# A change to a kernel

A Trainium2 kernel in raw Bass. Each change is traced through the code before it is run; then its result is given, and at the end why.

## The inputs

From the reference program:

~~~python
D_MODEL = 1024
BATCH = 1
SEQ = 256
DEPTH = 2
N_MEM = 256
D_MIX = D_MODEL
CONV_HEADS = 4
CONV_DIM = D_MIX // 4
CONV_WIDTH = 3
REC_HEADS = 4
REC_DIM = D_MIX // 2
REC_HEAD_DIM = REC_DIM // REC_HEADS
REC_EXPAND = 128
REC_FDIM = REC_HEADS * REC_EXPAND
CHUNK = 64
POOL_DIM = D_MIX - CONV_DIM - REC_DIM
POOL_WINDOWS = (2, 4, 8, 16)
POOL_GROUP = POOL_DIM // len(POOL_WINDOWS)
D_IN = 3 * CONV_DIM + 2 * REC_FDIM + 2 * REC_DIM + POOL_DIM
CA_HEADS = 4
CA_HEAD_DIM = D_MODEL // CA_HEADS
D_FF = 2816
ALPHA = (2.0 * DEPTH) ** 0.25
BETA = (8.0 * DEPTH) ** -0.25
LN_EPS = 1e-5
RMS_EPS = 1e-6
DEPTH_2 = 1
PLE_DIM = 256
LRU_WIDTH = D_MODEL
LRU_BLOCKS = 8
LRU_BLOCK = LRU_WIDTH // LRU_BLOCKS
CONV_WIDTH_2 = 4
LRU_C = 8.0
LRU_A_MIN = 0.9
LRU_A_MAX = 0.999
GLA_HEADS = 4
GLA_DK = D_MODEL // 2 // GLA_HEADS
GLA_DV = D_MODEL // GLA_HEADS
GLA_RANK = 16
GLA_TAU = 16.0
GLA_CHUNK = 64
N_EXPERTS = 32
TOP_K = 4
D_FF_2 = D_MODEL
SWIGLU_LIMIT = 7.0
SWIGLU_ALPHA = 1.702
def setup_inputs(seed=0):
    out = dict(first_inputs(seed))
    for name, value in second_inputs(seed + 1).items():
        if name != "x":
            out[name + "_2"] = value
    return out
def setup_inputs(seed=0):
    import zlib
    import numpy as np
    out = dict(_drawn_inputs(seed))
    spreads = {}
    factors = {'rec_norm_g': 4.74,
     'pool_scale': 3.691,
     'ln2_g_2': 8.66,
     'ln2_b_2': 8.146,
     'w_ple_gate_2': 23.656,
     'b_ple_gate_2': 200.0,
     'p_2': 5.97,
     'w_ple_2': 5.932}
    for name, (base, spread) in spreads.items():
        noise = np.random.default_rng([zlib.crc32(name.encode()), seed]).standard_normal(out[name].shape)
        drawn = base * np.exp(spread * noise) if base else spread * noise
        out[name] = __import__('jax').numpy.asarray(drawn.astype(out[name].dtype))
    for name, factor in factors.items():
        out[name] = (out[name] * factor).astype(out[name].dtype)
    return out
~~~

## The kernel

This version passes the check below. Parts that the changes do not touch are left out, as marked.

~~~python
from contextlib import ExitStack, contextmanager
import numpy as np
import concourse.bass as bass
from concourse import mybir
F32 = mybir.dt.float32
U8 = mybir.dt.uint8
ALU = mybir.AluOpType
ACT = mybir.ActivationFunctionType
AX = mybir.AxisListType
P = 128
T = 256
TT = T // P
D = 1024
DT = D // P
LAYERS = 2
FF = 2816
CH = 256
NCH = FF // CH
RING = 12
SLOT = 2048
ALPHA = (2.0 * LAYERS) ** 0.25
ALPHA2 = 2.0 ** 0.25
LN_EPS = 1e-5
HEADS = 4
LEVELS = 9
EXPERTS = 32
TOPK = 4
LIMIT = 7.0
SIG_ALPHA = 1.702
COLS1 = [("ln_g", 64), ("ln_b", 64)]
COLS2 = [("rec_lb", 8), ("rec_norm_g", 8), ("conv_w", 12), ("pool_scale", 4), ("conv_w_2", 32),
         ("conv_b_2", 8), ("lru_b_r_2", 8), ("lru_b_i_2", 8), ("lru_lambda_2", 8),
         ("gla_b_gate_2", 4), ("gla_norm_g_2", 2)]
COLS3 = [("ln1_g_2", 8), ("ln1_b_2", 8), ("ln2_g_2", 8), ("ln2_b_2", 8)]
Q, K, PR, SU, FQ, FK, AA, AX_, V, Y = 0, 1024, 2048, 3072, 4096, 5120, 6144, 7168, 7680, 9728
MEMT, KT, VM, CC, UP = 11776, 13824, 15872, 17920, 18432
PU, SA, SB, PM, TC = 8704, 18948, 19492, 20036, 20548
XC, XA, R, IG, TH = 11776, 13824, 13824, 15904, 17952
WORK = 20804
class Book:
    def __init__(self):
        self.place, self.per = {}, {}
        self.old_place, self.old_per = None, None
        self.slots = {}
        self.iters = {}
    def turn(self):
        self.old_place, self.old_per = self.place, self.per
        self.place, self.per = {}, {}
class Line:
    def __init__(self, book, sem, key, unit=1):
        self.book, self.sem, self.key, self.unit = book, sem, key, unit
        self.n, self.loops = 0, []
    def add(self, name):
        self.n += 1
        assert (self.key, name) not in self.book.place, (self.key, name)
        self.book.place[self.key, name] = (self.n, tuple(self.loops))
        return self.sem
    def at(self, name, plus=0, **iters):
        if self.book.old_place is None:
            return 1
        n, loops = self.book.old_place[self.key, name]
        v = plus + n
        for loop in loops:
            per = self.book.old_per[self.key, loop]
            it = iters[loop] if loop in iters else self.book.iters[loop]
            if per and not (isinstance(it, int) and it == 0):
                v = v + it * per
        return v * self.unit
@contextmanager
def counted(book, eng, name, n, lines):
    start = [ln.n for ln in lines]
    for ln in lines:
        ln.loops.append(name)
    with eng.Fori(0, n) as it:
        book.iters[name] = it
        yield it
    del book.iters[name]
    for ln, s in zip(lines, start):
        ln.loops.pop()
        ln.book.per[ln.key, name] = ln.n - s
        ln.n = s + (ln.n - s) * n
def program(nc, book, a):
    book.iters = {}
    with ExitStack() as ctx:
        def sb(name, shape, dt=F32):
            return ctx.enter_context(nc.sbuf_tensor(name, shape, dt))
        def line(name, unit=1):
            return Line(book, ctx.enter_context(nc.semaphore(name)), name, unit)
        ring = sb("ring", [P, RING, SLOT])
        h = sb("h", [P, TT, D])
        hn = sb("hn", [P, TT, D])
        hT = sb("hT", [P, DT, T])
        work = sb("work", [P, WORK])
        ident = sb("ident", [P, P])
        ones = sb("ones", [P, P])
# ... lines 96 to 102 left out
        mv = sb("mv", [P, TT, 2])
        rstd = sb("rstd", [P, TT])
        small = sb("small", [P, 64])
        taps = sb("taps", [P, 6])
        epsc = sb("epsc", [P, 3])
        smax = sb("smax", [P, HEADS, TT])
        ssum = sb("ssum", [P, HEADS, TT])
        brout = sb("brout", [1, 32])
        ps = ctx.enter_context(nc.psum_tensor("ps", [P, 8, 512], F32))
        loaded = [line(f"loaded{s}", 16) for s in range(RING)]
        used = [line(f"used{s}") for s in range(RING)]
        emptied = [line(f"emptied{b}") for b in range(8)]
        pe_full = line("pe_full")
        act_done = line("act_done")
        dve_done = line("dve_done")
        pool_done = line("pool_done")
        h_ready = line("h_ready")
        first = line("first_loads", 16)
        prm = line("param_loads", 16)
        out_done = line("out_done", 16)
        passed = ctx.enter_context(nc.semaphore("passed"))
        slot_of = book.slots
        def w(off, size, shape=None, **kw):
            v = work[:, off:off + size]
            return v.rearrange(shape, **kw) if shape else v
# ... lines 128 to 148 left out
        def key(tag, what, c):
            return (tag, what, c)
        def obank(tag, j):
            return (2, 3)[j] if tag == "r" else (2, 3, 4, 5)[j]
        def slot_used(eng, name, plus=0, **iters):
            s = slot_of[name]
            eng.wait_ge(used[s].sem, used[s].at(name, plus + 1, **iters))
        def plain(eng):
            eng.sem_inc(passed, 1)
        block = ctx.enter_context(nc.Block())
        @block.sync
        def _(sp):
            def once(dst, src):
                sp.dma_start(dst, src).then_inc(first.add(first.n), 16)
# ... lines 163 to 169 left out
            def load(name, src, shape, part=P, **kw):
                s = pos[0] % RING
                pos[0] += 1
                used[s].add(name)
                loaded[s].add(name)
                slot_of[name] = s
                n = 1
                for x in src.shape[1:]:
                    n *= x
                dst = ring[0:part, s, 0:n]
                if shape:
                    dst = dst.rearrange(shape, **kw)
                sp.wait_ge(used[s].sem, used[s].at(name))
                plain(sp)
                sp.dma_start(dst, src).then_inc(loaded[s].sem, 16)
            def align():
                pos[0] = -(-pos[0] // RING) * RING
            def columns(wt, c0):
                return wt.rearrange("(k p) n -> p k n", p=P)[:, :, c0:c0 + CH]
            def rows(wt, k0, n=2):
                return wt.rearrange("(k p) n -> p k n", p=P)[:, k0:k0 + n, :]
            def ln_params(name, g, b, i):
                s = pos[0] % RING
                pos[0] += 1
                used[s].add(name)
                loaded[s].add(name + ("g",))
                loaded[s].add(name)
                slot_of[name] = s
                sp.wait_ge(used[s].sem, used[s].at(name))
                plain(sp)
                for half, x in enumerate((g, b)):
                    sp.dma_start(ring[:, s, half * D:half * D + D],
                                 x[bass.ds(i, 1) if not isinstance(i, int) else slice(i, i + 1), :]
                                 .to_broadcast([P, D])).then_inc(loaded[s].sem, 16)
# ... lines 204 to 221 left out
                def wl(nm):
                    return a[nm].rearrange("l (k p) n -> p l k n", p=P)
# ... lines 224 to 228 left out
                def win_cols(name, c0):
                    load(name, win[:, L, :, c0:c0 + CH], "p (k n) -> p k n", k=DT)
                def full_cols(name, nm, c0):
                    load(name, wl(nm)[:, L, :, c0:c0 + CH], "p (k n) -> p k n", k=DT)
                def full_rows(name, nm, k0):
                    load(name, wl(nm)[:, L, k0:k0 + 2, :], "p (k n) -> p k n", k=2)
# ... lines 235 to 258 left out
            def cols2(name, c0):
                load(name, columns(win2, c0), "p (k n) -> p k n", k=DT)
# ... lines 261 to 284 left out
            ln_params(("lnp", "A"), a["ln1_g_2"], a["ln1_b_2"], 0)
            load("router", a["w_router_2"].rearrange("a (k p) n -> p (a k) n", p=P), "p (k n) -> p k n", k=DT)
            load("tri", a["c_tri"], None)
            load("bup", a["b_up_2"].rearrange("a e (j n) -> (a e j) n", n=P)
                 .rearrange("(b p) n -> p b n", p=P), "p (b n) -> p b n", b=4)
            load("bdown", a["b_down_2"].rearrange("a e n -> (a e) n"), None, part=32)
            align()
            wup = a["w_up_2"].rearrange("a e (k p) n -> p (a e) k n", p=P)
            wdn = a["w_down_2"].rearrange("a e (k p) n -> p (a e) k n", p=P)
            with counted(book, sp, "e", EXPERTS, loaded + used) as e:
                for what, j in (("g", 0), ("u", 0), ("g", 1), ("u", 1), ("d", 0), ("g", 2), ("u", 2),
                                ("d", 1), ("g", 3), ("u", 3), ("d", 2), ("d", 3)):
                    if what == "d":
                        load(("moe", what, j), wdn[:, e, 2 * j:2 * j + 2, :], "p (k n) -> p k n", k=2)
                    else:
# ... lines 300 to 309 left out
        def _(pe):
            for s in range(RING):
                pe.sem_inc(used[s].sem, 1)
            for b in range(8):
                pe.sem_inc(emptied[b].sem, 1)
            def open_bank(b, name):
                emptied[b].add(name)
                pe.wait_ge(emptied[b].sem, emptied[b].at(name))
            def arrived(name, plus=0):
                s = slot_of[name]
                pe.wait_ge(loaded[s].sem, loaded[s].at(name, plus))
                return s
            def by_columns(name, bank, x, key_=None):
                open_bank(bank, name)
                s = arrived(name)
                for pt in range(2):
                    for k in range(DT):
                        mm = pe.matmul(ps[:, bank, pt * T:pt * T + T],
                                       ring[:, s, k * CH + pt * P:k * CH + pt * P + P], x[:, k, :],
                                       start=(k == 0), stop=(k == DT - 1))
                mm.then_inc(used[s].sem, 1)
            def by_rows(name, lhs, is_first, is_last, plus=0):
                s = arrived(name, plus)
                for kk in range(2):
                    for t in range(TT):
                        for half in range(2):
                            mm = pe.matmul(ps[:, 4 + 2 * t + half, :], lhs(kk, t),
                                           ring[:, s, kk * D + half * 512:kk * D + half * 512 + 512],
                                           start=(is_first and kk == 0), stop=(is_last and kk == 1))
                mm.then_inc(used[s].sem, 1)
            def open_acc(name):
                for b in range(4, 8):
                    open_bank(b, name)
# ... lines 343 to 354 left out
                    pe.wait_ge(emptied[j].sem, emptied[j].at(("T", tag), 1))
            def after_ln(tag):
                def ready(t):
                    pe.wait_ge(dve_done.sem, dve_done.at(("hn", tag, t)))
                transposes(tag, hn, ready)
            def ffn(tag):
                def gate_up(c):
                    by_columns(key(tag, "gate", c), 2 * (c % 2), hT)
                    by_columns(key(tag, "up", c), 2 * (c % 2) + 1, hT)
                def down(c, i=None):
                    b = 2 * (c % 2) + 1
                    pe.wait_ge(emptied[b].sem, emptied[b].at(key(tag, "up", c), 1 if i is None else i * 2 + 1))
                    hid = w(FK + 512 * (c % 2) + 0, 512)
                    by_rows(key(tag, "down", c), lambda kk, t: hid[:, kk * T + t * P:kk * T + t * P + P],
                            c == 0, c == NCH - 1, 0 if i is None else i)
# ... lines 370 to 387 left out
                pe.wait_ge(loaded[s].sem, loaded[s].at(key(tag, "down", c), **{"c" + tag: 1}))
# ... lines 389 to 632 left out
            for b in range(4):
                mm = pe.transpose(ps[:, 1, b * P:b * P + P], ring[:, s, b * P:b * P + P], ident[:])
            mm.then_inc(used[s].sem, 1)
            open_bank(2, "gT")
            pe.wait_ge(dve_done.sem, dve_done.at("gates"))
            for t in range(TT):
                mm = pe.transpose(ps[0:32, 2, t * P:t * P + P], work[:, GATES + t * 32:GATES + t * 32 + 32], ident[:])
            mm.then_inc(pe_full.add("gT"), 1)
            pe.wait_ge(emptied[2].sem, emptied[2].at("gT", 1))
            open_acc("bd")
            s = arrived("bdown")
            for t in range(TT):
                for half in range(2):
                    mm = pe.matmul(ps[:, 4 + 2 * t + half, :], work[0:32, GT + t * P:GT + t * P + P],
                                   ring[0:32, s, half * 512:half * 512 + 512], start=True, stop=True)
            mm.then_inc(used[s].sem, 1)
            with counted(book, pe, "e", EXPERTS, emptied + [pe_full]) as e:
                def gate_up(j):
                    by_columns(("moe", "g", j), 2 * (j % 2), hT)
                    by_columns(("moe", "u", j), 2 * (j % 2) + 1, hT)
                def down(j):
                    pe.wait_ge(dve_done.sem, dve_done.at(("act", j)))
                    by_rows(("moe", "d", j), lambda kk, t: work[:, ACTT + (2 * j + kk) * T + t * P:ACTT + (2 * j + kk) * T + t * P + P],
                            j == 0, j == 3)
                gate_up(0)
                gate_up(1)
                open_acc("moe")
                down(0)
                gate_up(2)
                down(1)
                gate_up(3)
                down(2)
                down(3)
            open_bank(0, "ptok")
            s = arrived("ptok")
            for t in range(TT):
                for kt in range(2):
                    mm = pe.transpose(ps[:, 0, kt * T + t * P:kt * T + t * P + P],
                                      ring[:, s, t * 256 + kt * P:t * 256 + kt * P + P], ident[:])
            mm.then_inc(used[s].sem, 1)
            pe.wait_ge(emptied[0].sem, emptied[0].at("ptok", 1))
            after_ln("B")
# ... lines 675 to 694 left out
        def _(act):
            def done(ins, name):
                ins.then_inc(act_done.add(name), 1)
            def mine(name):
                act.wait_ge(act_done.sem, act_done.at(name))
            def copy_out(name, bank, dst, full):
                full()
                nc.scalar.copy(dst, ps[:, bank, :]).then_inc(emptied[bank].sem, 1)
            def pe_group(name):
                act.wait_ge(pe_full.sem, pe_full.at(name))
# ... lines 705 to 726 left out
            def ln(tag, gname, i):
                act.wait_ge(dve_done.sem, dve_done.at(("var", tag)))
                done(nc.scalar.activation(rstd[:], mv[:, :, 1], ACT.Sqrt, bias=epsc[:, 0:1]), ("std", tag))
                evac_T(tag, gname, i, hT)
# ... lines 731 to 807 left out
                def q_copy(j):
                    copy_out(None, 2 + j % 2, work[:, Q + 512 * j:Q + 512 * j + 512], lambda: slot_used(act, f"cq{j}"))
# ... lines 810 to 818 left out
                def p_copy(hd):
                    copy_out(None, 2, w(FK + 512 * (hd % 2), 512), lambda: pe_group(("pT", hd)))
# ... lines 821 to 924 left out
            slot_used(act, "bup")
            nc.scalar.copy(w(BUP, 512), ps[:, 1, :]).then_inc(emptied[1].sem, 1)
            pe_group("gT")
            nc.scalar.copy(work[0:32, GT:GT + T], ps[0:32, 2, 0:T]).then_inc(emptied[2].sem, 1)
            with counted(book, act, "e", EXPERTS, [act_done]) as e:
                for j in range(4):
                    act.wait_ge(emptied[2 * (j % 2)].sem, emptied[2 * (j % 2)].at(("moe", "g", j), 1))
                    done(nc.scalar.activation(work[:, SG + 512 * (j % 2):SG + 512 * (j % 2) + 512],
                                              work[:, GH + 512 * (j % 2):GH + 512 * (j % 2) + 512],
                                              ACT.Sigmoid, scale=SIG_ALPHA), ("sg", j))
            slot_used(act, "ptok")
            nc.scalar.copy(w(FQ, 512), ps[:, 0, :]).then_inc(emptied[0].sem, 1)
            ln("B", ("ln2_g_2", "ln2_b_2"), 0)
            slot_used(act, "pg3")
            act.wait_ge(h_ready.sem, h_ready.at(("h", "B")))
            for b in range(4, 8):
                t, half = (b - 4) // 2, b % 2
# ... lines 942 to 948 left out
        @block.vector
        def _(dve):
            v = nc.vector
            def done(ins, name):
                ins.then_inc(dve_done.add(name), 1)
            def link(ins):
                name = ("link", dve_done.n, tuple(dve_done.loops))
                ins.then_inc(dve_done.add(name), 1)
                dve.wait_ge(dve_done.sem, dve_done.at(name))
            def mine(name):
                dve.wait_ge(dve_done.sem, dve_done.at(name))
            def pe_group(name):
                dve.wait_ge(pe_full.sem, pe_full.at(name))
            def bank_empty(b, name, **iters):
                dve.wait_ge(emptied[b].sem, emptied[b].at(name, 1, **iters))
            def evac_T(tag, gname=None, i=None, dst=None):
                pe_group(("T", tag))
# ... lines 966 to 974 left out
            def ln(tag, gname, i, alpha, full, banked=True):
                full()
                dve.wait_ge(h_ready.sem, h_ready.at(("h", tag), -1))
                for t in range(TT):
                    for half in range(2):
                        c = slice(half * 512, half * 512 + 512)
                        src = ps[:, 4 + 2 * t + half, :] if banked else \
                            work[:, MACC + t * D + half * 512:MACC + t * D + half * 512 + 512]
                        ins = v.scalar_tensor_tensor(out=hn[:, t, c], in0=h[:, t, c], scalar=alpha, in1=src,
                                                     op0=ALU.mult, op1=ALU.add)
                        if banked:
                            ins.then_inc(emptied[4 + 2 * t + half].sem, 1)
                        else:
                            done(ins, ("x", tag, t, half))
                for t in range(TT):
                    for half in range(2):
                        if banked:
                            bank_empty(4 + 2 * t + half, acc_name(tag))
                        else:
                            mine(("x", tag, t, half))
                        ins = v.bn_stats(stat[:, t, half, :], hn[:, t, half * 512:half * 512 + 512])
                    done(ins, ("stats", tag, t))
                for t in range(TT):
                    mine(("stats", tag, t))
                    plain(dve)
                    ins = v.bn_aggr(mv[:, t, :], stat[:, t, :, :].rearrange("p a b -> p (a b)"))
                done(ins, ("var", tag))
                dve.wait_ge(act_done.sem, act_done.at(("std", tag)))
                link(v.reciprocal(rstd[:], rstd[:]))
                for t in range(TT):
                    done(v.tensor_scalar(hn[:, t, :], hn[:, t, :], mv[:, t, 0:1], rstd[:, t:t + 1],
                                         ALU.subtract, ALU.mult), ("hn", tag, t))
                evac_T(tag, gname, i, hT)
            def acc_name(tag):
                return {0: ("f1", "acc"), 1: "wo", 2: "co", 3: ("f2", "acc"), "A": "w2o"}[tag]
# ... lines 1010 to 1049 left out
                dve.wait_ge(emptied[6].sem, emptied[6].at(("A", tag, 8, 0), 1))
# ... lines 1051 to 1179 left out
            dve.wait_ge(act_done.sem, act_done.at("mult"))
# ... lines 1181 to 1231 left out
            s = slot_of["tri"]
            dve.wait_ge(loaded[s].sem, loaded[s].at("tri"))
            for t in range(TT):
                li = lg[:, t:t + 1, :].broadcast_to([P, 32, 32])
# ... lines 1236 to 1239 left out
                link(v.tensor_tensor(eq, li, lj, ALU.is_equal))
                link(v.tensor_tensor(w(CMP + 1024, 1024), w(CMP + 1024, 1024), ring[:, s, 0:1024], ALU.mult))
                link(v.tensor_tensor(w(CMP, 1024), w(CMP, 1024), w(CMP + 1024, 1024), ALU.add))
                link(v.tensor_reduce(work[:, RANK + 32 * t:RANK + 32 * t + 32], gt, AX.X, ALU.add))
            link(v.tensor_scalar(w(RANK, 64), w(RANK, 64), float(TOPK), None, ALU.is_lt))
            v.memset(small[:, 60:61], 0.0).then_inc(used[s].sem, 1)
            dve.wait_ge(act_done.sem, act_done.at("rexp"))
            link(v.tensor_tensor(w(GATES, 64), w(GATES, 64), w(RANK, 64), ALU.mult))
            link(v.tensor_reduce(small[:, 42:44], w(GATES, 64, "p (t e) -> p t e", t=TT), AX.X, ALU.add))
            link(v.reciprocal(small[:, 42:44], small[:, 42:44]))
            for t in range(TT):
                x = work[:, GATES + 32 * t:GATES + 32 * t + 32]
                ins = v.tensor_scalar(x, x, small[:, 42 + t:43 + t], None, ALU.mult)
            done(ins, "gates")
            slot_used(dve, "bdown")
            for b in range(4, 8):
                v.tensor_copy(work[:, MACC + 512 * (b - 4):MACC + 512 * (b - 4) + 512], ps[:, b, :])\
                    .then_inc(emptied[b].sem, 1)
            for b in range(4, 8):
                bank_empty(b, "bd")
            bank_empty(1, "bup")
            with counted(book, dve, "e", EXPERTS, [dve_done]) as e:
                def swish(j):
                    g, b = 2 * (j % 2), 512 * (j % 2)
                    slot_used(dve, ("moe", "g", j))
                    for kk in range(2):
                        ins = v.tensor_scalar(work[:, GH + b + kk * T:GH + b + kk * T + T], ps[:, g, kk * T:kk * T + T],
                                              work[:, bass.ds(e * 16 + (BUP + 2 * j + kk), 1)], LIMIT, ALU.add, ALU.min)
                    ins.then_inc(emptied[g].sem, 1)
                    slot_used(dve, ("moe", "u", j))
                    for kk in range(2):
                        ins = v.tensor_scalar(work[:, UH + b + kk * T:UH + b + kk * T + T], ps[:, g + 1, kk * T:kk * T + T],
                                              work[:, bass.ds(e * 16 + (BUP + 8 + 2 * j + kk), 1)], LIMIT, ALU.add, ALU.min)
                    ins.then_inc(emptied[g + 1].sem, 1)
                    bank_empty(g + 1, ("moe", "u", j))
                    uh, gh, sg = (work[:, o + b:o + b + 512] for o in (UH, GH, SG))
                    link(v.tensor_scalar(uh, uh, -LIMIT, 1.0, ALU.max, ALU.add))
                    bank_empty(g, ("moe", "g", j))
                    link(v.tensor_tensor(uh, uh, gh, ALU.mult))
                    dve.wait_ge(act_done.sem, act_done.at(("sg", j)))
                    done(v.tensor_tensor(work[:, ACTT + 512 * j:ACTT + 512 * j + 512], uh, sg, ALU.mult), ("act", j))
                for j in range(4):
                    swish(j)
                slot_used(dve, ("moe", "d", 3))
                for t in range(TT):
                    for half in range(2):
                        b = 4 + 2 * t + half
                        x = work[:, MACC + t * D + half * 512:MACC + t * D + half * 512 + 512]
                        v.scalar_tensor_tensor(out=x, in0=ps[:, b, :], scalar=work[:, bass.ds(e + (GATES + 32 * t), 1)],
                                               in1=x, op0=ALU.mult, op1=ALU.add).then_inc(emptied[b].sem, 1)
                for b in range(4, 8):
                    bank_empty(b, "moe")
            ln("B", ("ln2_g_2", "ln2_b_2"), 0, ALPHA2, lambda: None, banked=False)
            slot_used(dve, "wple")
            dve.wait_ge(h_ready.sem, h_ready.at(("h", "B")))
            for t in range(TT):
                for half in range(2):
# ... lines 1297 to 1306 left out
            def done(ins, name):
                ins.then_inc(pool_done.add(name), 1)
            def link(ins):
                name = ("link", pool_done.n, tuple(pool_done.loops))
                ins.then_inc(pool_done.add(name), 1)
                pool.wait_ge(pool_done.sem, pool_done.at(name))
                plain(pool)
            def residual(tag):
                name = ("lnp", tag)
                s = slot_of[name]
                pool.wait_ge(loaded[s].sem, loaded[s].at(name))
                for t in range(TT):
                    pool.wait_ge(dve_done.sem, dve_done.at(("hn", tag, t)))
                    link(g.tensor_tensor(h[:, t, :], hn[:, t, :], ring[:, s, 0:D], ALU.mult))
                    ins = g.tensor_tensor(h[:, t, :], h[:, t, :], ring[:, s, D:2 * D], ALU.add)
                    if t == 1:
                        ins.then_inc(h_ready.add(("h", tag)), 1)
                pool.wait_ge(h_ready.sem, h_ready.at(("h", tag)))
                pool.sem_inc(used[s].sem, 1)
# ... lines 1326 to 1371 left out
                done(g.tensor_tensor(x, x, work[:, TH + 512 * (j % 2):TH + 512 * (j % 2) + 512], ALU.mult), ("mb", j))
            residual("A")
            residual("B")
LOGIT, RANK, GATES, GT, CMP = 0, 64, 128, 192, 1024
BUP, GH, UH, SG = 3072, 6144, 7168, 8192
ACTT, MACC = 9728, 11776
_SHAPES = {}
_INS = ['x', 'mem', 'ffn1_gate', 'ffn1_up', 'ffn1_down', 'w_in', 'conv_w', 'rec_lb', 'rec_norm_g', 'pool_w',
# ... lines 1380 to 1383 left out
def constants():
# ... lines 1385 to 1392 left out
    count[:, :, 16] = window
    tri = np.broadcast_to((np.arange(32)[None, :] < np.arange(32)[:, None]).reshape(1, 1024), (P, 1024))
    return {"c_ident": np.eye(P, dtype=np.float32), "c_mask": mask,
            "c_cnt": (1.0 / count).astype(np.float32), "c_tri": np.ascontiguousarray(tri, dtype=np.float32)}
def kernel(**inputs):
    import concourse.bacc as _bacc
    from concourse.bass_utils import run_bass_kernel_spmd as _run
    arrays = {n: np.ascontiguousarray(inputs[n]) for n in _INS}
    arrays.update(constants())
    book = Book()
    for _ in range(2):
        nc = _bacc.Bacc("TRN2", target_bir_lowering=False, num_devices=1)
        a = {n: nc.dram_tensor(f"in_{n}_dram", v.shape, mybir.dt.from_np(v.dtype), kind="ExternalInput").ap()
             for n, v in arrays.items()}
        a["out"] = nc.dram_tensor("out_0_dram", (1, T, D), F32, kind="ExternalOutput").ap()
        program(nc, book, a)
        book.turn()
    r = _run(nc, [{f"in_{n}_dram": v for n, v in arrays.items()}], core_ids=[0])
    return r.results[0]["out_0_dram"]
~~~

## The check

Each version is built for the chip and then run in the instruction-level simulator with its race detector on. The run must end, and the outputs must be finite and agree with the reference within bounds. A version can fail by a data race, a semaphore race, a deadlock, NaN or inf, wrong values, a read of memory that it has not written, or a refusal by the build. The simulator fills memory that was never written with NaN and refuses most reads of bytes that still belong to an earlier tile.

## Change 1, to the kernel above

~~~diff
--- before.py
+++ after.py
@@ -26,6 +26,7 @@
 EXPERTS = 32
 TOPK = 4
 LIMIT = 7.0
+CAP = 64
 SIG_ALPHA = 1.702
 COLS1 = [("ln_g", 64), ("ln_b", 64)]
 COLS2 = [("rec_lb", 8), ("rec_norm_g", 8), ("conv_w", 12), ("pool_scale", 4), ("conv_w_2", 32),
@@ -67,18 +68,39 @@
                 v = v + it * per
         return v * self.unit
 @contextmanager
-def counted(book, eng, name, n, lines):
+def counted(book, eng, name, n, lines, also=None):
     start = [ln.n for ln in lines]
     for ln in lines:
         ln.loops.append(name)
     with eng.Fori(0, n) as it:
         book.iters[name] = it
+        if also:
+            book.iters[also] = it
         yield it
     del book.iters[name]
     for ln, s in zip(lines, start):
         ln.loops.pop()
         ln.book.per[ln.key, name] = ln.n - s
         ln.n = s + (ln.n - s) * n
+class Fork:
+    def __init__(self, book, eng, name, lines):
+        self.book, self.eng, self.name, self.lines = book, eng, name, lines
+        self.start = [ln.n for ln in lines]
+        self.most = list(self.start)
+    def end(self, branch, offset):
+        for i, ln in enumerate(self.lines):
+            self.book.place[ln.key, (self.name, branch)] = (ln.n, ())
+            if self.book.old_place is not None:
+                ends = [self.book.old_place[ln.key, (self.name, b)][0] for b in ("few", "many")]
+                if max(ends) > ln.n:
+                    if ln.n > self.start[i]:
+                        self.eng.wait_ge(ln.sem, ln.n + offset[i])
+                    self.eng.sem_inc(ln.sem, max(ends) - ln.n)
+            self.most[i] = max(self.most[i], ln.n)
+            ln.n = self.start[i]
+    def join(self):
+        for ln, n in zip(self.lines, self.most):
+            ln.n = n
 def program(nc, book, a):
     book.iters = {}
     with ExitStack() as ctx:
@@ -103,6 +125,7 @@
         mv = sb("mv", [P, TT, 2])
         rstd = sb("rstd", [P, TT])
         small = sb("small", [P, 64])
+        most = sb("most", [P, 1], mybir.dt.int32)
         taps = sb("taps", [P, 6])
         epsc = sb("epsc", [P, 3])
         smax = sb("smax", [P, HEADS, TT])
@@ -116,6 +139,7 @@
         act_done = line("act_done")
         dve_done = line("dve_done")
         pool_done = line("pool_done")
+        sel_ready = line("sel_ready")
         h_ready = line("h_ready")
         first = line("first_loads", 16)
         prm = line("param_loads", 16)
@@ -285,6 +309,7 @@
             ln_params(("lnp", "A"), a["ln1_g_2"], a["ln1_b_2"], 0)
             load("router", a["w_router_2"].rearrange("a (k p) n -> p (a k) n", p=P), "p (k n) -> p k n", k=DT)
             load("tri", a["c_tri"], None)
+            load("before", a["c_moe"].rearrange("p a n -> p (a n)"), None)
             load("bup", a["b_up_2"].rearrange("a e (j n) -> (a e j) n", n=P)
                  .rearrange("(b p) n -> p b n", p=P), "p (b n) -> p b n", b=4)
             load("bdown", a["b_down_2"].rearrange("a e n -> (a e) n"), None, part=32)
@@ -292,8 +317,7 @@
             wup = a["w_up_2"].rearrange("a e (k p) n -> p (a e) k n", p=P)
             wdn = a["w_down_2"].rearrange("a e (k p) n -> p (a e) k n", p=P)
             with counted(book, sp, "e", EXPERTS, loaded + used) as e:
-                for what, j in (("g", 0), ("u", 0), ("g", 1), ("u", 1), ("d", 0), ("g", 2), ("u", 2),
-                                ("d", 1), ("g", 3), ("u", 3), ("d", 2), ("d", 3)):
+                for what, j in [(x, j) for j in range(4) for x in "gu"] + [("d", j) for j in range(4)]:
                     if what == "d":
                         load(("moe", what, j), wdn[:, e, 2 * j:2 * j + 2, :], "p (k n) -> p k n", k=2)
                     else:
@@ -319,8 +343,8 @@
                 s = slot_of[name]
                 pe.wait_ge(loaded[s].sem, loaded[s].at(name, plus))
                 return s
-            def by_columns(name, bank, x, key_=None):
-                open_bank(bank, name)
+            def by_columns(name, bank, x, content=None):
+                open_bank(bank, content or name)
                 s = arrived(name)
                 for pt in range(2):
                     for k in range(DT):
@@ -646,23 +670,96 @@
                     mm = pe.matmul(ps[:, 4 + 2 * t + half, :], work[0:32, GT + t * P:GT + t * P + P],
                                    ring[0:32, s, half * 512:half * 512 + 512], start=True, stop=True)
             mm.then_inc(used[s].sem, 1)
-            with counted(book, pe, "e", EXPERTS, emptied + [pe_full]) as e:
-                def gate_up(j):
-                    by_columns(("moe", "g", j), 2 * (j % 2), hT)
-                    by_columns(("moe", "u", j), 2 * (j % 2) + 1, hT)
-                def down(j):
-                    pe.wait_ge(dve_done.sem, dve_done.at(("act", j)))
-                    by_rows(("moe", "d", j), lambda kk, t: work[:, ACTT + (2 * j + kk) * T + t * P:ACTT + (2 * j + kk) * T + t * P + P],
-                            j == 0, j == 3)
-                gate_up(0)
-                gate_up(1)
-                open_acc("moe")
-                down(0)
-                gate_up(2)
-                down(1)
-                gate_up(3)
-                down(2)
-                down(3)
+            open_bank(0, "pos")
+            s = arrived("before")
+            chosen = [work[:, CHOSEN + 32 * t:CHOSEN + 32 * t + 32] for t in range(TT)]
+            before = ring[:, s, 0:P]
+            for o, terms in ((0, [(before, chosen[0])]), (32, [(ones[:], chosen[0]), (before, chosen[1])]),
+                             (64, [(ones[:], chosen[0]), (ones[:], chosen[1])])):
+                for i, (lhs, rhs) in enumerate(terms):
+                    mm = pe.matmul(ps[:, 0, o:o + 32], lhs, rhs, start=(i == 0), stop=(i == len(terms) - 1))
+            mm.then_inc(pe_full.add("pos"), 1)
+            def gather(name):
+                open_bank(2, name)
+                for k in range(DT):
+                    for t in range(TT):
+                        mm = pe.matmul(ps[:, 2, k * CAP:k * CAP + CAP], h[:, t, k * P:k * P + P],
+                                       work[:, GS + t * CAP:GS + t * CAP + CAP], start=(t == 0), stop=(t == TT - 1))
+                mm.then_inc(pe_full.add(name), 1)
+            def few():
+                pe.wait_ge(h_ready.sem, h_ready.at(("h", "A")))
+                pe.wait_ge(sel_ready.sem, sel_ready.at("sel0"))
+                gather("xg0")
+                with counted(book, pe, "few", EXPERTS, emptied + [pe_full], "e") as e:
+                    open_bank(2, "GT")
+                    pe.wait_ge(sel_ready.sem, sel_ready.at("sel", -1))
+                    for t in range(TT):
+                        mm = pe.transpose(ps[:, 2, t * P:t * P + P], work[:, GG + t * P:GG + t * P + P], ident[:])
+                    mm.then_inc(pe_full.add("GT"), 1)
+                    for x in range(2):
+                        open_bank(x, ("gu", x))
+                        for j in (2 * x, 2 * x + 1):
+                            for what, o in (("g", 0), ("u", 256)):
+                                s = arrived(("moe", what, j))
+                                for f in range(2):
+                                    c0 = o + (j % 2 * 2 + f) * CAP
+                                    for k in range(DT):
+                                        mm = pe.matmul(ps[:, x, c0:c0 + CAP], ring[:, s, k * CH + f * P:k * CH + f * P + P],
+                                                       work[:, XG + k * CAP:XG + k * CAP + CAP],
+                                                       start=(k == 0), stop=(k == DT - 1))
+                                mm.then_inc(used[s].sem, 1)
+                    pe.wait_ge(sel_ready.sem, sel_ready.at("sel"))
+                    gather("xg")
+                    open_bank(3, "y")
+                    for j in range(4):
+                        if j % 2 == 0:
+                            pe.wait_ge(dve_done.sem, dve_done.at(("few", j // 2)))
+                        s = arrived(("moe", "d", j))
+                        for kk in range(2):
+                            f = 2 * j + kk
+                            for half in range(2):
+                                mm = pe.matmul(ps[half * CAP:half * CAP + CAP, 3, :],
+                                               work[:, ACTS + f * CAP:ACTS + f * CAP + CAP],
+                                               ring[:, s, kk * D + half * 512:kk * D + half * 512 + 512],
+                                               start=(f == 0), stop=(f == DT - 1))
+                        mm.then_inc(used[s].sem, 1)
+                    pe.wait_ge(emptied[3].sem, emptied[3].at("y", 1))
+                    for t in range(TT):
+                        for half in range(2):
+                            lo = half * CAP
+                            mm = pe.matmul(ps[:, 4 + 2 * t + half, :], work[lo:lo + CAP, GGT + t * P:GGT + t * P + P],
+                                           work[lo:lo + CAP, YS:YS + 512], start=False, stop=False,
+                                           skip_group_check=True)
+                    mm.then_inc(pe_full.add("back"), 1)
+            def many():
+                with counted(book, pe, "many", EXPERTS, emptied + [pe_full], "e") as e:
+                    def gate_up(j):
+                        by_columns(("moe", "g", j), 2 * (j % 2), hT, ("all", "g", j))
+                        by_columns(("moe", "u", j), 2 * (j % 2) + 1, hT, ("all", "u", j))
+                    def down(j):
+                        pe.wait_ge(dve_done.sem, dve_done.at(("act", j)))
+                        by_rows(("moe", "d", j), lambda kk, t: work[:, ACTT + (2 * j + kk) * T + t * P:ACTT + (2 * j + kk) * T + t * P + P],
+                                j == 0, j == 3)
+                    gate_up(0)
+                    gate_up(1)
+                    open_acc("moe")
+                    down(0)
+                    gate_up(2)
+                    down(1)
+                    gate_up(3)
+                    down(2)
+                    down(3)
+            pe.wait_ge(dve_done.sem, dve_done.at("most"))
+            lines = emptied + [pe_full]
+            fork = Fork(book, pe, "experts", lines)
+            n = pe.value_load(most[0:1, 0:1])
+            with pe.If(n < CAP + 1):
+                few()
+                fork.end("few", [1] * 8 + [0])
+            with pe.Else():
+                many()
+                fork.end("many", [1] * 8 + [0])
+            fork.join()
             open_bank(0, "ptok")
             s = arrived("ptok")
             for t in range(TT):
@@ -926,12 +1023,34 @@
             nc.scalar.copy(w(BUP, 512), ps[:, 1, :]).then_inc(emptied[1].sem, 1)
             pe_group("gT")
             nc.scalar.copy(work[0:32, GT:GT + T], ps[0:32, 2, 0:T]).then_inc(emptied[2].sem, 1)
-            with counted(book, act, "e", EXPERTS, [act_done]) as e:
-                for j in range(4):
-                    act.wait_ge(emptied[2 * (j % 2)].sem, emptied[2 * (j % 2)].at(("moe", "g", j), 1))
-                    done(nc.scalar.activation(work[:, SG + 512 * (j % 2):SG + 512 * (j % 2) + 512],
-                                              work[:, GH + 512 * (j % 2):GH + 512 * (j % 2) + 512],
-                                              ACT.Sigmoid, scale=SIG_ALPHA), ("sg", j))
+            def few():
+                copy_out(None, 2, w(XG, 512), lambda: pe_group("xg0"))
+                with counted(book, act, "few", EXPERTS, [act_done], "e") as e:
+                    pe_group("GT")
+                    nc.scalar.copy(w(GGT, 256), ps[:, 2, 0:256]).then_inc(emptied[2].sem, 1)
+                    for x in range(2):
+                        act.wait_ge(dve_done.sem, dve_done.at(("gh", x)))
+                        done(nc.scalar.activation(w(SG + 256 * x, 256), w(GH + 256 * x, 256), ACT.Sigmoid,
+                                                  scale=SIG_ALPHA), ("sig", x))
+                    copy_out(None, 2, w(XG, 512), lambda: pe_group("xg"))
+                    copy_out(None, 3, w(YS, 512), lambda: slot_used(act, ("moe", "d", 3)))
+            def many():
+                with counted(book, act, "many", EXPERTS, [act_done], "e") as e:
+                    for j in range(4):
+                        act.wait_ge(emptied[2 * (j % 2)].sem, emptied[2 * (j % 2)].at(("all", "g", j), 1))
+                        done(nc.scalar.activation(work[:, SG + 512 * (j % 2):SG + 512 * (j % 2) + 512],
+                                                  work[:, GH + 512 * (j % 2):GH + 512 * (j % 2) + 512],
+                                                  ACT.Sigmoid, scale=SIG_ALPHA), ("sg", j))
+            act.wait_ge(dve_done.sem, dve_done.at("most"))
+            fork = Fork(book, act, "experts", [act_done])
+            n = act.value_load(most[0:1, 0:1])
+            with act.If(n < CAP + 1):
+                few()
+                fork.end("few", [0])
+            with act.Else():
+                many()
+                fork.end("many", [0])
+            fork.join()
             slot_used(act, "ptok")
             nc.scalar.copy(w(FQ, 512), ps[:, 0, :]).then_inc(emptied[0].sem, 1)
             ln("B", ("ln2_g_2", "ln2_b_2"), 0)
@@ -949,10 +1068,12 @@
         @block.vector
         def _(dve):
             v = nc.vector
+            links = [0]
             def done(ins, name):
                 ins.then_inc(dve_done.add(name), 1)
             def link(ins):
-                name = ("link", dve_done.n, tuple(dve_done.loops))
+                links[0] += 1
+                name = ("link", links[0])
                 ins.then_inc(dve_done.add(name), 1)
                 dve.wait_ge(dve_done.sem, dve_done.at(name))
             def mine(name):
@@ -1240,55 +1361,103 @@
                 link(v.tensor_tensor(eq, li, lj, ALU.is_equal))
                 link(v.tensor_tensor(w(CMP + 1024, 1024), w(CMP + 1024, 1024), ring[:, s, 0:1024], ALU.mult))
                 link(v.tensor_tensor(w(CMP, 1024), w(CMP, 1024), w(CMP + 1024, 1024), ALU.add))
-                link(v.tensor_reduce(work[:, RANK + 32 * t:RANK + 32 * t + 32], gt, AX.X, ALU.add))
-            link(v.tensor_scalar(w(RANK, 64), w(RANK, 64), float(TOPK), None, ALU.is_lt))
+                link(v.tensor_reduce(work[:, CHOSEN + 32 * t:CHOSEN + 32 * t + 32], gt, AX.X, ALU.add))
+            link(v.tensor_scalar(w(CHOSEN, 64), w(CHOSEN, 64), float(TOPK), None, ALU.is_lt))
             v.memset(small[:, 60:61], 0.0).then_inc(used[s].sem, 1)
             dve.wait_ge(act_done.sem, act_done.at("rexp"))
-            link(v.tensor_tensor(w(GATES, 64), w(GATES, 64), w(RANK, 64), ALU.mult))
+            link(v.tensor_tensor(w(GATES, 64), w(GATES, 64), w(CHOSEN, 64), ALU.mult))
             link(v.tensor_reduce(small[:, 42:44], w(GATES, 64, "p (t e) -> p t e", t=TT), AX.X, ALU.add))
             link(v.reciprocal(small[:, 42:44], small[:, 42:44]))
             for t in range(TT):
                 x = work[:, GATES + 32 * t:GATES + 32 * t + 32]
                 ins = v.tensor_scalar(x, x, small[:, 42 + t:43 + t], None, ALU.mult)
             done(ins, "gates")
+            s = slot_of["before"]
+            dve.wait_ge(loaded[s].sem, loaded[s].at("before"))
+            v.tensor_copy(w(IOTA, P), ring[:, s, P:2 * P])
+            pe_group("pos")
+            v.tensor_copy(w(POS, 64), ps[:, 0, 0:64]).then_inc(used[s].sem, 1)
+            link(v.tensor_reduce(small[:, 44:45], ps[:, 0, 64:96], AX.X, ALU.max))
+            v.tensor_copy(most[:], small[:, 44:45]).then_inc(emptied[0].sem, 1)
+            bank_empty(0, "pos")
+            done(v.memset(small[:, 62:63], 0.0), "most")
+            bank_empty(1, "bup")
+            def biases_out():
+                for b in range(4, 8):
+                    v.tensor_copy(work[:, MACC + 512 * (b - 4):MACC + 512 * (b - 4) + 512], ps[:, b, :])\
+                        .then_inc(emptied[b].sem, 1)
+                link(v.memset(small[:, 63:64], 0.0))
+            def select(i, name):
+                for t in range(TT):
+                    at = [work[:, bass.ds(i + (o + 32 * t), 1)] if not isinstance(i, int)
+                          else work[:, o + 32 * t + i:o + 32 * t + i + 1] for o in (POS, CHOSEN, GATES)]
+                    v.tensor_scalar(w(GS + t * CAP, CAP), w(IOTA, CAP), at[0], at[1], ALU.is_equal, ALU.mult)
+                    ins = v.tensor_scalar(w(GG + t * P, P), w(IOTA, P), at[0], at[2], ALU.is_equal, ALU.mult)
+                ins.then_inc(sel_ready.add(name), 1)
+            def few():
+                select(0, "sel0")
+                with counted(book, dve, "few", EXPERTS, [dve_done, sel_ready], "e") as e:
+                    pe_group("GT")
+                    select(e + 1, "sel")
+                    for x in range(2):
+                        slot_used(dve, ("moe", "u", 2 * x + 1))
+                        bg, bu = (work[:, bass.ds(e * 16 + (BUP + o + 4 * x), 4)].rearrange("p (f o) -> p f o", o=1)
+                                  .broadcast_to([P, 4, CAP]) for o in (0, 8))
+                        gh, uh = (w(o + 256 * x, 256) for o in (GH, UH))
+                        tiles = lambda ap: ap.rearrange("p (f c) -> p f c", f=4)
+                        link(v.tensor_tensor(tiles(gh), tiles(ps[:, x, 0:256]), bg, ALU.add))
+                        done(v.tensor_scalar(gh, gh, LIMIT, None, ALU.min), ("gh", x))
+                        v.tensor_tensor(tiles(uh), tiles(ps[:, x, 256:512]), bu, ALU.add).then_inc(emptied[x].sem, 1)
+                        bank_empty(x, ("gu", x))
+                        link(v.tensor_scalar(uh, uh, LIMIT, -LIMIT, ALU.min, ALU.max))
+                        link(v.scalar_tensor_tensor(out=uh, in0=uh, scalar=1.0, in1=gh, op0=ALU.add, op1=ALU.mult))
+                        dve.wait_ge(act_done.sem, act_done.at(("sig", x)))
+                        done(v.tensor_tensor(w(ACTS + 256 * x, 256), uh, w(SG + 256 * x, 256), ALU.mult), ("few", x))
+                dve.wait_ge(pe_full.sem, pe_full.at("back", few=EXPERTS - 1))
+                biases_out()
+            def many():
+                biases_out()
+                with counted(book, dve, "many", EXPERTS, [dve_done], "e") as e:
+                    def swish(j):
+                        g, b = 2 * (j % 2), 512 * (j % 2)
+                        slot_used(dve, ("moe", "g", j))
+                        for kk in range(2):
+                            ins = v.tensor_scalar(work[:, GH + b + kk * T:GH + b + kk * T + T], ps[:, g, kk * T:kk * T + T],
+                                                  work[:, bass.ds(e * 16 + (BUP + 2 * j + kk), 1)], LIMIT, ALU.add, ALU.min)
+                        ins.then_inc(emptied[g].sem, 1)
+                        slot_used(dve, ("moe", "u", j))
+                        for kk in range(2):
+                            ins = v.tensor_scalar(work[:, UH + b + kk * T:UH + b + kk * T + T], ps[:, g + 1, kk * T:kk * T + T],
+                                                  work[:, bass.ds(e * 16 + (BUP + 8 + 2 * j + kk), 1)], LIMIT, ALU.add, ALU.min)
+                        ins.then_inc(emptied[g + 1].sem, 1)
+                        bank_empty(g + 1, ("all", "u", j))
+                        uh, gh, sg = (work[:, o + b:o + b + 512] for o in (UH, GH, SG))
+                        link(v.tensor_scalar(uh, uh, -LIMIT, 1.0, ALU.max, ALU.add))
+                        bank_empty(g, ("all", "g", j))
+                        link(v.tensor_tensor(uh, uh, gh, ALU.mult))
+                        dve.wait_ge(act_done.sem, act_done.at(("sg", j)))
+                        done(v.tensor_tensor(work[:, ACTT + 512 * j:ACTT + 512 * j + 512], uh, sg, ALU.mult), ("act", j))
+                    for j in range(4):
+                        swish(j)
+                    slot_used(dve, ("moe", "d", 3))
+                    for t in range(TT):
+                        for half in range(2):
+                            b = 4 + 2 * t + half
+                            x = work[:, MACC + t * D + half * 512:MACC + t * D + half * 512 + 512]
+                            v.scalar_tensor_tensor(out=x, in0=ps[:, b, :], scalar=work[:, bass.ds(e + (GATES + 32 * t), 1)],
+                                                   in1=x, op0=ALU.mult, op1=ALU.add).then_inc(emptied[b].sem, 1)
+                    for b in range(4, 8):
+                        bank_empty(b, "moe")
+            fork = Fork(book, dve, "experts", [dve_done])
             slot_used(dve, "bdown")
-            for b in range(4, 8):
-                v.tensor_copy(work[:, MACC + 512 * (b - 4):MACC + 512 * (b - 4) + 512], ps[:, b, :])\
-                    .then_inc(emptied[b].sem, 1)
-            for b in range(4, 8):
-                bank_empty(b, "bd")
-            bank_empty(1, "bup")
-            with counted(book, dve, "e", EXPERTS, [dve_done]) as e:
-                def swish(j):
-                    g, b = 2 * (j % 2), 512 * (j % 2)
-                    slot_used(dve, ("moe", "g", j))
-                    for kk in range(2):
-                        ins = v.tensor_scalar(work[:, GH + b + kk * T:GH + b + kk * T + T], ps[:, g, kk * T:kk * T + T],
-                                              work[:, bass.ds(e * 16 + (BUP + 2 * j + kk), 1)], LIMIT, ALU.add, ALU.min)
-                    ins.then_inc(emptied[g].sem, 1)
-                    slot_used(dve, ("moe", "u", j))
-                    for kk in range(2):
-                        ins = v.tensor_scalar(work[:, UH + b + kk * T:UH + b + kk * T + T], ps[:, g + 1, kk * T:kk * T + T],
-                                              work[:, bass.ds(e * 16 + (BUP + 8 + 2 * j + kk), 1)], LIMIT, ALU.add, ALU.min)
-                    ins.then_inc(emptied[g + 1].sem, 1)
-                    bank_empty(g + 1, ("moe", "u", j))
-                    uh, gh, sg = (work[:, o + b:o + b + 512] for o in (UH, GH, SG))
-                    link(v.tensor_scalar(uh, uh, -LIMIT, 1.0, ALU.max, ALU.add))
-                    bank_empty(g, ("moe", "g", j))
-                    link(v.tensor_tensor(uh, uh, gh, ALU.mult))
-                    dve.wait_ge(act_done.sem, act_done.at(("sg", j)))
-                    done(v.tensor_tensor(work[:, ACTT + 512 * j:ACTT + 512 * j + 512], uh, sg, ALU.mult), ("act", j))
-                for j in range(4):
-                    swish(j)
-                slot_used(dve, ("moe", "d", 3))
-                for t in range(TT):
-                    for half in range(2):
-                        b = 4 + 2 * t + half
-                        x = work[:, MACC + t * D + half * 512:MACC + t * D + half * 512 + 512]
-                        v.scalar_tensor_tensor(out=x, in0=ps[:, b, :], scalar=work[:, bass.ds(e + (GATES + 32 * t), 1)],
-                                               in1=x, op0=ALU.mult, op1=ALU.add).then_inc(emptied[b].sem, 1)
-                for b in range(4, 8):
-                    bank_empty(b, "moe")
+            n = dve.value_load(most[0:1, 0:1])
+            with dve.If(n < CAP + 1):
+                few()
+                fork.end("few", [0])
+            with dve.Else():
+                many()
+                fork.end("many", [0])
+            fork.join()
             ln("B", ("ln2_g_2", "ln2_b_2"), 0, ALPHA2, lambda: None, banked=False)
             slot_used(dve, "wple")
             dve.wait_ge(h_ready.sem, h_ready.at(("h", "B")))
@@ -1372,8 +1541,9 @@
                 done(g.tensor_tensor(x, x, work[:, TH + 512 * (j % 2):TH + 512 * (j % 2) + 512], ALU.mult), ("mb", j))
             residual("A")
             residual("B")
-LOGIT, RANK, GATES, GT, CMP = 0, 64, 128, 192, 1024
-BUP, GH, UH, SG = 3072, 6144, 7168, 8192
+LOGIT, CHOSEN, GATES, GT, POS, IOTA, GS, GG, CMP = 0, 64, 128, 192, 448, 512, 640, 768, 1024
+BUP, GGT, XG, YS, ACTS = 3072, 3584, 4096, 4608, 5120
+GH, UH, SG = 6144, 7168, 8192
 ACTT, MACC = 9728, 11776
 _SHAPES = {}
 _INS = ['x', 'mem', 'ffn1_gate', 'ffn1_up', 'ffn1_down', 'w_in', 'conv_w', 'rec_lb', 'rec_norm_g', 'pool_w',
@@ -1393,6 +1563,7 @@
     count[:, :, 16] = window
     tri = np.broadcast_to((np.arange(32)[None, :] < np.arange(32)[:, None]).reshape(1, 1024), (P, 1024))
     return {"c_ident": np.eye(P, dtype=np.float32), "c_mask": mask,
+            "c_moe": np.stack([(s < t).astype(np.float32), np.broadcast_to((t % CAP).astype(np.float32), (P, P))], 1),
             "c_cnt": (1.0 / count).astype(np.float32), "c_tri": np.ascontiguousarray(tri, dtype=np.float32)}
 def kernel(**inputs):
     import concourse.bacc as _bacc
~~~

### Trace

1. The diff, hunk by hunk.
- `CAP = 64`; `counted` gains the alias `also`; class `Fork` pads semaphore counts so that both branches end equal.
- New `most` [P,1] int32 and new line `sel_ready`.
- SP: new load "before" ([P,256]: mask and iota); expert loads reordered to g0,u0..g3,u3,d0..d3.
- PE: `by_columns` takes a bank name; "pos" matmuls into bank 0; `gather` into bank 2; `few`/`many` under `If`.
- ACT: copies to XG, GGT, YS; sigmoid; fork.
- DVE: link names from a counter; RANK renamed CHOSEN; IOTA, POS, `most`; `select`; `few`/`many`; fork.
- New offsets in `work`; constant `c_moe`.

2. Layout and constants. LOGIT 0-64, CHOSEN 64-128, GATES 128-192, GT 192-448, POS 448-512, IOTA 512-640, GS 640-768, GG 768-1024, BUP 3072-3584, GGT 3584-3840, XG 4096, YS 4608, ACTS 5120-5632. These are disjoint. `s` and `t` of `c_moe` are defined in left-out lines. In the last trip `select(32)` reads columns POS+63+1 = 512 (IOTA), CHOSEN+64 = GATES and GATES+64 = 192 (GT). GT is written only on partitions 0:32. Earlier phases use `work` 0..1024 as Q on all partitions, so those bytes are written and finite.

3. Does the ring stall on "before"? One more load precedes `align()`. Its slot is released by `tensor_copy(w(POS, 64), ...).then_inc(used[s].sem, 1)`, which follows `pe_group("pos")`. PE issues "pos" after "bd", which needs only "gT" and "bdown". No cycle appears. The release also has to cover the IOTA copy out of `ring[:, s, P:2 * P]`. That copy carries no increment and is covered only through the later DVE instruction, which is the in-order queue case.

4. PE reads for "pos". CHOSEN is linked before "gates", and PE waited on "gates" earlier. `arrived("before")` covers the mask. Three groups share bank 0 at columns 0, 32 and 64, and each is finished before the next `start=True`. The Trainium skill, "PSUM — Partial Sum Buffer", says that first_mm clears bits over the bank and leaves the data, so finished groups survive. The same holds for `gather` and for the gate/up groups.

5. Who orders IOTA's write before its read? The writer is `v.tensor_copy(w(IOTA, P), ...)`, with no `then_inc`. The first reader is `select(0, "sel0")`. Between them DVE runs `link(tensor_reduce ...)`, which waits on the completion of a later instruction, and then `bank_empty(0, "pos")`. POS is written with an increment on `used[s]` that DVE does not wait on before `select`, but the link comes after it too. A wait on a later instruction of the same strict-FIFO queue lies between write and read, so this closes. `most` is written before `bank_empty(0, "pos")`, and PE and ACT wait on "most".

6. Which branch runs? There are 1024 assignments over 32 experts, a mean of 32. The largest count may be above or below 64, and the data decides. Both branches are traced.

7. Fork counts on `emptied`. Increments per bank:
- few: bank 2 gets 1+64, banks 0, 1 and 3 get 32 each, banks 4-7 get none beyond "bd".
- many: banks 0-3 get 64 each, banks 4-7 get 32 each.
PE pads after `wait_ge(ln.sem, ln.n + 1)`, but only `if ln.n > self.start[i]`. In few, banks 4-7 have `ln.n == start`, so PE does `sem_inc(emptied[4..7], 32)` with no wait. Let n be the count of "bd". The semaphore stands at n until `biases_out` raises it to n+1. The next `open_bank` waits for n+33 = n+32+1, so it needs both increments. That holds in either order.

8. Are other waits met by the padding? `sem_inc` is a sequencer instruction, and the page cited in step 4 warns that it can fire before earlier matmuls finish. On `pe_full`, few adds 1+96 and many adds 0, so the padding falls in many, where nothing waits in that range. On `dve_done`, few has 32·10+1 and many 32·12+1, so DVE waits for its own count and then adds 64. ACT pads `act_done` in few after waiting for its own count. On `emptied[0]` in few, PE waits for the last DVE release and adds 32, which jumps from n+33 to n+65. DVE's `bank_empty(0, ("gu", 0))` in trip 31 waits for n+33. PE's padding is not ordered against that DVE wait in itself. But PE pads after waiting on ("few", 0), which DVE signals after `bank_empty`, so bank 0 closes, and bank 1 closes through ("few", 1). `sel_ready` is not forked and is unused afterwards.

9. few, GS and GG reuse. In trip e DVE waits on "GT" and then overwrites GG and GS. "GT" completes after the previous `gather` on PE, since matmuls finish in program order. PE's `sel_ready.at("sel", -1)` gives 1 at e=0 (sel0), 2 at e=1 and 32 at e=31. `at("sel")` gives e+2. Both match. The two `select` writes of each t go to separate regions, and the last carries the increment.

10. few, XG. PE's gate/up reads XG after `open_bank(2, "GT")`, which waits on ACT's XG copy. ACT rewrites XG after "xg", which follows the gate/up matmuls. GGT is read after `emptied[3]` "y"+1, from a later ACT copy; `gather("xg")` also opened bank 2 after the GGT copy. The next GGT write waits on the next "GT", which follows "back". YS is rewritten after d3 of the next trip. ACTS is rewritten after `slot_used(u)` of the next trip. GH is rewritten after ("few", x), but is that ordered? `done(... ("few", x))` reads `uh` and SG and DVE does not wait on it. For x=0 the next overwrite follows the links of x=1. For x=1 it follows the links of the next trip's x=0. ACT's SG rewrite waits on ("gh", x) of the next trip. All of these close.

11. few, uh·gh. `gh` is written by `done(..., ("gh", x))` with no self wait, but `bank_empty` and a link lie before its read.

12. few, PSUM accumulation. Bank 3: half 0 writes partitions 0-63 and half 1 writes 64-127, which are different quadrants, so the two open groups are independent. "back": `start=False` onto banks 4-7, whose bits "bd" set on every column, so the matmuls add. Row tiles 0 and 64 go to different banks (4+2t versus 5+2t). The build may object to partition offsets on fp32 operands or to `skip_group_check`; the Trainium skill does not say.

13. The read of `most` on DVE. `value_load` follows `bank_empty(0, "pos")`, which is the write's own increment. The memset "most" is not awaited by DVE but touches only `small[:, 62]`.

14. many, removed waits. `bank_empty(b, "bd")` is replaced by `link(memset)`, a wait on a later instruction, and it orders the MACC copies before the first accumulate. `slot_used(dve, "bdown")` stays ahead of the fork. With the new load order, all twelve slots still map one to one per trip, so the slot that down(0) waits for is slot 8, which was freed in the previous trip.

15. Weighing. No printed line gives a certain fault. The open risks are the accesses ordered only through a later instruction's increment (the IOTA copy against the slot refill, the MACC copies), the unwaited padding of `emptied[4..7]`, and builder checks on branches. The riskiest is the padding of banks 4-7, closed by the next `open_bank` needing both increments. The forecast is a pass, with a race the likeliest failure.

Verdict before the run: it passes the check (chance of passing: 57 in 100).

### Result

The version passed the check.

## Why change 1 passed

A near version failed with a semaphore race:

~~~text
SemaphoreRace: DVE (I-6364) waits for semaphore $128 emptied4 >= 17, which can be met by PE (I-3825) (incremented it to 48) and also by DVE (I-6357) (incremented it to 49): on hardware the wait may pass after either.
~~~

From that version to this one:

~~~diff
--- before.py
+++ after.py
@@ -1387,6 +1387,5 @@
                     v.tensor_copy(work[:, MACC + 512 * (b - 4):MACC + 512 * (b - 4) + 512], ps[:, b, :])\
                         .then_inc(emptied[b].sem, 1)
-                for b in range(4, 8):
-                    bank_empty(b, "bd")
+                link(v.memset(small[:, 63:64], 0.0))
             def select(i, name):
                 for t in range(TT):
~~~

It holds because no DVE wait on `emptied[4..7]` falls inside the range that PE pads. The riskiest place is `Fork.end` on PE in `few`: banks 4-7 get no `add` there, so `if ln.n > self.start[i]` skips the wait and PE adds 32 without waiting for DVE's copies out of these banks.

The near version ended `biases_out` with `bank_empty(b, "bd")`, a wait for `emptied4 >= 17`, so "bd" counts 16. In `few`, `biases_out` runs after the last "back", unordered with the padding. PE's padding gives 16+32 = 48 (I-3825) and DVE's copy then gives 49 (I-6357). Either meets the wait of I-6364. The message names both: an increment that the wait did not count but that can meet it, here PE's, is a race when it is ordered neither after the wait nor after the increments that the wait counted. Those numbers also show that the run took `few`.

The original kernel has the same wait, protected because only the copy could lift the count from "bd" to "bd"+1.

This version uses `link(v.memset(small[:, 63:64], 0.0))`, a wait on `dve_done`, which only DVE raises. The next opening of these banks (lines left out) likely waits for n+33, 49 on bank 4, which needs both increments.

The memset completes behind the copies on a queue that the Trainium skill, "PSUM — Partial Sum Buffer", calls strict FIFO. The simulator accepted that; the chip and the branch `many` are likely not run.

The trace in hindsight. Step 7 decided it: padding without a wait on banks 4-7, and n+33 (49 on bank 4) needing both increments. It did not name `link(memset)` in `few` as what removes the n+1 wait; step 14 treated that line only for `many`.

Recounted: step 8, "few has 32·10+1". A trip has 3 links and 2 `done` per x, 5·2 = 10, so that stands; many's "32·12+1" stands too. Step 5, "link comes after" POS, also stands. One clause is false: step 3 says that "bd" needs only "gT" and "bdown", but `open_acc("bd")` also waits on `emptied[4..7]`. It did no harm, since the run ended.

Step 7's next `open_bank` and step 2's earlier Q writes rest on left-out lines. The pass settles step 12's build doubts and, in the simulator only, ordering through later increments. Step 14 is likely not run.

To carry over. When a change pads semaphore counts to even out two branches, list every wait whose threshold lies inside the padded range and check that the padding, where the wait does not count it, is ordered after the wait or after the increments that the wait counted. Where neither order holds, a wait for an engine's own write can go on a semaphore that no other engine raises in that range.
